# A change to a kernel

A Trainium2 kernel in raw Bass. Each change is traced through the code before it is run; then its result is given, and at the end why.

## The inputs

From the reference program:

~~~python
D_MODEL = 1024
BATCH = 1
SEQ = 512
DEPTH = 1
MIX_WIDTH = 512
RG_BLOCKS = 8
RG_BLOCK = MIX_WIDTH // RG_BLOCKS
RG_C = 8.0
CONV_WIDTH = 4
SB_HEADS = 8
SB_HEAD_DIM = MIX_WIDTH // SB_HEADS
Q_BLOCK = 128
HG_HEADS = 4
HG_KEY_DIM = MIX_WIDTH // HG_HEADS
HG_VAL_DIM = MIX_WIDTH // HG_HEADS
HG_CHUNK = 64
D_FF = 4 * D_MODEL
N_BRANCH = 3
N_NORMS = 4
EPS = 1e-6
LB_FLOOR = 1e-30
IN_WIDTHS = (MIX_WIDTH,) * 8 + (D_MODEL,) * 3
D_IN = 8 * MIX_WIDTH + 3 * D_MODEL
kernel_name = "hybrid_rglru_stickbreak_hgrn2_trunk"
_drawn_inputs = setup_inputs
def setup_inputs(seed: int = 0) -> dict:
    key = jax.random.key(seed)
    ks = jax.random.split(key, 20)
    f32 = jnp.float32
    nrm = lambda k, s: jax.random.normal(k, s, f32)
    x = nrm(ks[0], (BATCH, SEQ, D_MODEL))
    ln_gains = 1.0 + 0.02 * nrm(ks[1], (DEPTH, N_NORMS, D_MODEL))
    w_in = nrm(ks[2], (DEPTH, D_MODEL, D_IN)) * D_MODEL ** -0.5
    conv_w = nrm(ks[3], (DEPTH, CONV_WIDTH, MIX_WIDTH)) * CONV_WIDTH ** -0.5
    conv_b = 0.01 * nrm(ks[4], (DEPTH, MIX_WIDTH))
    rg_w_a = nrm(ks[5], (DEPTH, RG_BLOCKS, RG_BLOCK, RG_BLOCK)) * RG_BLOCK ** -0.5
    rg_b_a = 0.01 * nrm(ks[6], (DEPTH, MIX_WIDTH))
    rg_w_x = nrm(ks[7], (DEPTH, RG_BLOCKS, RG_BLOCK, RG_BLOCK)) * RG_BLOCK ** -0.5
    rg_b_x = 0.01 * nrm(ks[8], (DEPTH, MIX_WIDTH))
    u = jax.random.uniform(ks[9], (DEPTH, MIX_WIDTH), f32, minval=0.9, maxval=0.999)
    p = u ** (1.0 / RG_C)
    rg_lambda = jnp.log(p) - jnp.log1p(-p)
    lb_logits = 0.1 * nrm(ks[10], (DEPTH, MIX_WIDTH))
    hgrn_norm = 1.0 + 0.02 * nrm(ks[11], (DEPTH, HG_VAL_DIM))
    w_branch = nrm(ks[12], (DEPTH, N_BRANCH, MIX_WIDTH, D_MODEL)) * MIX_WIDTH ** -0.5
    w_out = nrm(ks[13], (DEPTH, D_MODEL, D_MODEL)) * D_MODEL ** -0.5
    w_up = nrm(ks[14], (DEPTH, D_MODEL, D_FF)) * D_MODEL ** -0.5
    w_down = nrm(ks[15], (DEPTH, D_FF, D_MODEL)) * D_FF ** -0.5
    return {"x": x, "ln_gains": ln_gains, "w_in": w_in, "conv_w": conv_w, "conv_b": conv_b,
            "rg_w_a": rg_w_a, "rg_b_a": rg_b_a, "rg_w_x": rg_w_x, "rg_b_x": rg_b_x,
            "rg_lambda": rg_lambda, "lb_logits": lb_logits, "hgrn_norm": hgrn_norm,
            "w_branch": w_branch, "w_out": w_out, "w_up": w_up, "w_down": w_down}
def setup_inputs(seed=0):
    import zlib
    import numpy as np
    out = dict(_drawn_inputs(seed))
    spreads = {}
    factors = {}
    for name, (base, spread) in spreads.items():
        noise = np.random.default_rng([zlib.crc32(name.encode()), seed]).standard_normal(out[name].shape)
        drawn = base * np.exp(spread * noise) if base else spread * noise
        out[name] = __import__('jax').numpy.asarray(drawn.astype(out[name].dtype))
    for name, factor in factors.items():
        out[name] = (out[name] * factor).astype(out[name].dtype)
    return out
~~~

## The kernel

This version passes the check below. Parts that the changes do not touch are left out, as marked.

~~~python
from contextlib import ExitStack
import concourse.bass as bass
from concourse import mybir
F32 = mybir.dt.float32
F32R = mybir.dt.float32r
I8 = mybir.dt.int8
ALU = mybir.AluOpType
ACT = mybir.ActivationFunctionType
P = 128
RAW = 4
MRAW = 4
RING = 8
EPS = 1e-6
LB_FLOOR = 1e-30
RG_C = 8.0
EXP_SET = "exp_and_others"
EXP_LN_SET = "natural_log_exp_and_others"
SIGMOID_SET = "sigmoid_and_others"
SILU_SET = "silu_and_others"
SQRT_SET = "sqrt_and_others"
GROUPS = [
    ("tok", 6),
# ... lines 23 to 32 left out
G_I, G_RG, G_Q, G_F, G_SQ, G_SK, G_SV = range(7)
G_GA = (7, 9)
G_GB = (11, 12)
G_G = 13
G_GC = (16, 17)
G_OUT = (20, 21)
RG_AT = 4 * G_RG
NS = 4 * len(GROUPS)
UNITS = [2 if kind == "br" else 4 for kind, _ in GROUPS]
FIRST_UNIT = [sum(UNITS[:g]) for g in range(len(GROUPS) + 1)]
NU = FIRST_UNIT[-1]
OWNER = [g for g, n in enumerate(UNITS) for _ in range(n)]
BY_ACT = {G_I, G_SQ, G_SK, G_SV, *G_OUT}
HG_AT = [16 + 4 * h for h in range(4)]
ATT_Z = (33, 36, 38, 40, 43, 45, 47, 49)
ATT_S = (36, 38, 40, 43, 45, 47, 49, 51)
ON_AT = 54
YC_AT = 64
LEVELS = (32, 16, 8, 4, 2, 1)
def split_slots():
    at = [[] for _ in range(NS)]
    for g in range(1, len(GROUPS)):
        for u in range(UNITS[g]):
            at[4 * (g - 1) + u * 4 // UNITS[g]].append(FIRST_UNIT[g] + u)
    for u in range(4):
        at[NS - 4 + u].append(NU + u)
    return at
def trunk(nc, x, ln_gains, w_in, conv_w, conv_b, rg_w_a, rg_b_a, rg_w_x, rg_b_x,
          rg_lambda, lb_logits, hgrn_norm, w_branch, w_out, w_up, w_down, out):
    _, S, D = x.shape
    W = conv_b.shape[1]
    FF = w_up.shape[2]
    assert (S, D, W, FF) == (512, 1024, 512, 4096)
    NF = FF // 1024
    SPLIT_AT = split_slots()
# ... lines 68 to 74 left out
    def unit_source(U):
        g = OWNER[U]
        u = U - FIRST_UNIT[g]
        kind, what = GROUPS[g]
        if kind == "br":
            return wbr_v[what[0], what[1], u]
        return wout_v[what, u] if kind == "out" else win_v[what, u]
    with ExitStack() as ctx:
        def sb(name, shape, dt=F32):
            return ctx.enter_context(nc.sbuf_tensor(name, shape, dt))
        def sem(name):
            return ctx.enter_context(nc.semaphore(name))
# ... lines 87 to 90 left out
        yhi = sb("yhi", [P, 8, 512], F32R)
        ylo = sb("ylo", [P, 8, 512], F32R)
        raw = sb("raw", [P, RAW, 2, 512])
        arena = sb("arena", [P, 18944])
        def at(col, *dims):
            n = 1
            for d in dims:
                n *= d
            ap = arena[:, col:col + n]
            if len(dims) == 2:
                ap = ap.rearrange("p (a b) -> p a b", b=dims[1])
            return ap
        XPW = 515
        rg_xp = at(0, 4, XPW)
        rg_xc = at(14336, 4, 512)
        rg_m = at(8192, 4, 512)
        rg_u = at(10240, 4, 512)
        rg_a = at(16896, 4, 512)
        rg_wa = at(16384, 4, 128)
        rg_wx = at(5632, 4, 128)
        hg_b = at(0, 4, 512)
        hg_k = at(2048, 4, 512)
        hg_q = at(4096, 4, 512)
        hg_v = at(6144, 4, 512)
        lev_q = [at(12288, 512), at(12800, 512)]
        lev_k = [at(13312, 512), at(13824, 512)]
        attn_t = at(14336, 4, 128)
        qb = at(14848, 512)
        kdt = at(15360, 4, 128)
        states = at(15872, 7, 128)
        f_t = at(12288, 4, 512)
        sb_v = at(16896, 4, 512)
        sb_q = at(8192, 4, 512)
        sb_k = at(10240, 4, 512)
# ... lines 125 to 151 left out
        scan_keep = sb("scan_keep", [P, 512])
        NPAR = 36
# ... lines 154 to 167 left out
        pmain = ctx.enter_context(nc.psum_tensor("pmain", [P, 2, 512], F32))
        pside = ctx.enter_context(nc.psum_tensor("pside", [P, 6, 512], F32))
# ... lines 170 to 184 left out
        act_free, dve_free = sem("act_free"), sem("dve_free")
# ... lines 186 to 192 left out
        mean_ready, half_sum, half_mean = sem("mean_ready"), sem("half_sum"), sem("half_mean")
        gain0_ready = sem("gain0_ready")
        xn_ready, xn_t, h_hi, h_lo = sem("xn_ready"), sem("xn_t"), sem("h_hi"), sem("h_lo")
        rg_conv, rg_gate, rg_sig, rg_tanh, rg_exp, rg_ix, rg_a2 = (
            sem(n) for n in ("rg_conv", "rg_gate", "rg_sig", "rg_tanh", "rg_exp", "rg_ix", "rg_a2"))
        rg_mult2, rg_mult, rg_out, ya_hi, ya_lo = (
            sem(n) for n in ("rg_mult2", "rg_mult", "rg_out", "ya_hi", "ya_lo"))
        q_sig, f_ln, f_abs, f_lse, f_k, b_ready = (
            sem(n) for n in ("q_sig", "f_ln", "f_abs", "f_lse", "f_k", "b_ready"))
        lev_d, lev_e, lev_qe, lev_ke, lev_p, lev_m = (sem(f"lev_{n}") for n in ("d", "e", "qe", "ke", "p", "m"))
        kd_t, kd_ready, kv_done, st_ready, o_done, o_ready = (
            sem(n) for n in ("kd_t", "kd_ready", "kv_done", "st_ready", "o_done", "o_ready"))
# ... lines 205 to 214 left out
        def free_count(s):
            mine = (s // 4) in BY_ACT
            n = sum(1 for r in range(s + 1) if ((r // 4) in BY_ACT) == mine)
            return (act_free if mine else dve_free), n
        LAST = "last round"
        def rnd(f):
            return NF - 1 if f is LAST else f
        def mlp_tile(f, k):
            if type(f) is int and f == 0 and k in (2, 3):
                return pside[:, 4 + k - 2, :]
            return pmain[:, (NS + k) % 2]
        DVE_FREE0 = sum(1 for r in range(NS) if (r // 4) not in BY_ACT)
        def hi_of(t):
            return t.bitcast(F32)
        def halves(buf, m):
            v = buf.rearrange("p (b two m) -> p b two m", two=2, m=m)
            return v[:, :, 0, :], v[:, :, 1, :]
        @block.sync
        def _(sp):
            def load_unit(U):
                if U >= RAW:
                    sp.wait_ge(w_lo, U - RAW + 1)
                sp.dma_start(raw[:, U % RAW], unit_source(U)).then_inc(raw_in[U % RAW], 16)
            def load_x(t):
                sp.dma_start(xin[:, t], x_v[t]).then_inc(x_in[t], 16)
# ... lines 240 to 282 left out
        def _(pool):
            count = [0]
            def step(ins):
                count[0] += 1
                ins.then_inc(pool_step, 1)
                pool.wait_ge(pool_step, count[0])
            g = nc.gpsimd
            g.memset(epsb[:], EPS)
# ... lines 291 to 296 left out
            step(g.affine_select(out=ntri[:], in_=ntri[:], compare_op=ALU.is_ge, fill=0.0, base=0,
                                 pattern=[[-1, P]], channel_multiplier=1))
            step(g.memset(scan_keep[:], 1.0))
            g.memset(scan_keep[:].rearrange("p (c n) -> p c n", n=64)[:, :, 0:1], 0.0).then_inc(const_ready, 1)
            g.memset(rg_wa, 0.0)
            g.memset(rg_wx, 0.0).then_inc(rgw_zero, 1)
            step(g.memset(masks[:], 0))
            for l, m in enumerate(LEVELS):
                second = masks[:, l, :].rearrange("p (b two m) -> p b two m", two=2, m=m)[:, :, 1, :]
                nb = P // (2 * m)
                step(g.memset(second, 1))
                step(g.affine_select(out=second, in_=second, compare_op=ALU.is_ge, fill=0.0, base=0,
                                     pattern=[[-2 * m, nb], [0, m]], channel_multiplier=1))
                last = g.affine_select(out=second, in_=second, compare_op=ALU.is_ge, fill=0.0, base=m - 1,
                                       pattern=[[2 * m, nb], [0, m]], channel_multiplier=-1)
                if l < len(LEVELS) - 1:
                    step(last)
            last.then_inc(const_ready, 1)
            def level_k(h, p):
                if h == 0 and p == 0:
                    pool.wait_ge(f_k, 4)
                    pool.wait_ge(b_ready, 4)
                for i in range(2):
                    r = 2 * p + i
                    if r == 0:
                        continue
                    pool.wait_ge(lev_e, 7 * h + r)
                    if r >= 3:
                        pool.wait_ge(lev_p, 7 * h + r - 1)
                    elif h:
                        pool.wait_ge(lev_p, 7 * h)
                        pool.wait_ge(kd_t, h)
                    if r == 7:
                        g.tensor_tensor(lev_k[i], hg_k[:, h], lev_q[i], ALU.mult).then_inc(lev_ke, 1)
                    else:
                        first = [halves(b, LEVELS[r - 1])[0] for b in (lev_k[i], hg_k[:, h], lev_q[i])]
                        g.tensor_tensor(*first, ALU.mult).then_inc(lev_ke, 1)
            def causal(buf, done):
                diag = buf[:, 0:1152].rearrange("p (b n) -> p b n", n=128)[:, 0:9:4, :]
                g.affine_select(out=diag, in_=diag, compare_op=ALU.is_gt, fill=0.0, base=0,
                                pattern=[[0, 3], [1, P]], channel_multiplier=-1)
                g.affine_select(out=buf[:, 896:1024], in_=buf[:, 896:1024], compare_op=ALU.is_gt, fill=0.0,
                                base=0, pattern=[[1, P]], channel_multiplier=-1).then_inc(done, 1)
            for s in range(NS):
                kind, what = GROUPS[s // 4]
                if kind == "br" and what[0]:
                    d = 4 * what[1] + s % 4
                    pool.wait_ge(*free_count(s))
                    g.tensor_tensor(merged[d], merged[d], br_t[d % 2], ALU.add).then_inc(merged_sum, 1)
                if RG_AT + 2 <= s < RG_AT + 6:
                    j = s - RG_AT - 2
                    pool.wait_ge(rg_sig, 2 * j + 2)
                    g.tensor_tensor(rg_u[:, j], rg_u[:, j], rg_xc[:, j], ALU.mult).then_inc(rg_ix, 1)
                if s == RG_AT + 6:
                    pool.wait_ge(rg_exp, 4)
                    pool.wait_ge(rg_ix, 4)
                    g.tensor_tensor(rg_xc, rg_a, rg_a, ALU.mult).then_inc(rg_a2, 1)
                for h, b in enumerate(HG_AT):
                    if b <= s < b + 4:
                        level_k(h, s - b)
                for a in range(8):
                    if s == ATT_S[a]:
                        pool.wait_ge(w_exp, a + 1)
                        causal(stick[a % 2], w_ready)
                for a in range(8):
                    if s == ATT_Z[a]:
                        pool.wait_ge(sp_ready, a + 1)
                        causal(stick[a % 2], sp_masked)
            pool.wait_ge(xn_t, 8)
            g.memset(o4, 0.0).then_inc(sum_zero, 1)
        @block.scalar
        def _(act):
            a_ = nc.scalar
            n = {}
            def mark(ins, s):
                n[s.name] = n.get(s.name, 0) + 1
                ins.then_inc(s, 1)
                n["last"] = (s, n[s.name])
            def after():
                act.wait_ge(*n["last"])
            def step(ins):
                mark(ins, act_step)
            def split_hi(U):
                act.wait_ge(raw_in[U % RAW], 16 * (U // RAW + 1))
                if U >= RING:
                    act.wait_ge(tile_done, 4 * (OWNER[U - RING] + 1))
                mark(a_.activation(whi[:, U % RING], raw[:, U % RAW], ACT.Copy), w_hi)
            def split_hi_mlp(f, u):
                act.wait_ge(mraw_in[u % MRAW], 64 * f + 16 * (u // MRAW + 1))
                act.wait_ge(tile_done, 16 * f + (NS + 4 * (u // 4) - 4))
                a_.activation(whi[:, (NU + u) % RING], mraw[:, u % MRAW], ACT.Copy).then_inc(w_hi, 1)
            loaded = [None]
            def tables(name):
                if loaded[0] != name:
                    a_.preload_act_table_set(name)
                    loaded[0] = name
            def mean_root(t, rest=None):
                mark(a_.activation(ss[:, t:t + 1], ss[:, t:t + 1], ACT.Sqrt, scale=1.0 / D,
                                   bias=epsb[:] if rest is None else rest), rms_done)
            def round_t(dst, t, bank):
                src = pside[:, bank:bank + 2, :].rearrange("p a (b n) -> p (a b) n", n=P)
                mark(a_.activation(dst[:, :, t * P:(t + 1) * P], src, ACT.Copy), h_hi)
            def second_mean(t):
                act.wait_ge(mean_ready, t + 1)
                step(a_.activation(sq, x1[:, t], ACT.Square, accum_out=ss[:, t:t + 1]))
                after()
                mean_root(t)
# ... lines 404 to 416 left out
            def channel_constants():
                act.wait_ge(par_ready, 1)
                tables(EXP_LN_SET)
                step(a_.activation(ca, c_lam, ACT.Abs))
                after()
                step(a_.activation(ca, ca, ACT.Exp, scale=-1.0))
                after()
                mark(a_.activation(ca, ca, ACT.Ln, bias=1.0), chan_a)
                act.wait_ge(chan_d, 2)
                mark(a_.activation(ln1mlb, cb, ACT.Ln, bias=1.0, scale=-1.0), chan_a)
                act.wait_ge(chan_d, 3)
                mark(a_.activation(lnlb, cc, ACT.Ln), chan_a)
            def rg_sigmoids(j):
                act.wait_ge(rg_gate, j + 1)
                tables(SIGMOID_SET)
                mark(a_.activation(rg_a[:, j], ph[0], ACT.Sigmoid, bias=c_ba[:, j:j + 1]), rg_sig)
                r_there = n["last"]
                mark(a_.activation(rg_u[:, j], ph[1], ACT.Sigmoid, bias=c_bx[:, j:j + 1]), rg_sig)
                if j == 0:
                    act.wait_ge(chan_d, 1)
                act.wait_ge(*r_there)
                mark(a_.activation(rg_m[:, j], rg_a[:, j], ACT.Tanh, scale=c8n[:, j:j + 1]), rg_tanh)
            def forget_gate(first, second):
                tables(EXP_LN_SET)
                if first is not None:
                    a = f_t[:, first]
                    act.wait_ge(tile_done, 4 * G_F + first + 1)
                    step(a_.activation(a, pmain[:, first % 2], ACT.Abs))
                    a_there = n["last"]
                if second is not None:
                    b = f_t[:, second]
                    act.wait_ge(*free_count(4 * G_F + second))
                    mark(a_.activation(b, hg_b[:, second], ACT.Abs, bias=ln_diff[:, second:second + 1]), f_abs)
                    b_there = n["last"]
                if first is not None:
                    act.wait_ge(*a_there)
                    step(a_.activation(a, a, ACT.Exp, scale=-1.0))
                    a_there = n["last"]
                if second is not None:
                    act.wait_ge(*b_there)
                    step(a_.activation(b, b, ACT.Exp, scale=-1.0))
                    b_there = n["last"]
                if first is not None:
                    act.wait_ge(*a_there)
                    mark(a_.activation(a, a, ACT.Ln, bias=1.0), f_ln)
                if second is not None:
                    act.wait_ge(*b_there)
                    mark(a_.activation(b, b, ACT.Ln, bias=1.0), f_lse)
                    mark(a_.activation(hg_k[:, second], hg_k[:, second], ACT.Exp, scale=-1.0,
                                       bias=ln1mlb[:, second:second + 1]), f_k)
            def level_exp(h, p):
                for i in range(2):
                    r = 2 * p + i
                    if r == 0:
                        continue
                    act.wait_ge(lev_d, 7 * h + r)
                    if r == 7:
                        mark(a_.activation(lev_q[i], lev_q[i], ACT.Exp, scale=-1.0), lev_e)
                    else:
                        first, second = halves(lev_q[i], LEVELS[r - 1])
                        a_.activation(first, first, ACT.Exp, scale=-1.0)
                        mark(a_.activation(second, second, ACT.Exp), lev_e)
                if p == 3:
                    if h:
                        act.wait_ge(o_done, h)
                        act.wait_ge(st_ready, 7 * h)
                    step(a_.activation(dec[:], hg_b[:, h].rearrange("p (c n) -> p c n", n=64)[:, :, 63], ACT.Exp))
                    mark(a_.activation(qb, hg_b[:, h], ACT.Exp), kd_ready)
            for s in range(NS):
# ... lines 486 to 488 left out
                        split_hi(U)
                    else:
                        split_hi_mlp(0, U - NU)
                if s == 4 * G_F + 4:
                    forget_gate(None, 3)
                for h, b in enumerate(HG_AT):
                    if b <= s < b + 4:
                        level_exp(h, s - b)
                ps = pmain[:, s % 2]
                if g in BY_ACT or g == G_Q:
                    act.wait_ge(tile_done, s + 1)
                if g == G_Q:
                    tables(SIGMOID_SET)
                    mark(a_.activation(hg_q[:, j], ps, ACT.Sigmoid), q_sig)
                if RG_AT + 2 <= s < RG_AT + 6:
                    rg_sigmoids(s - RG_AT - 2)
                if s == RG_AT + 5:
                    tables(EXP_LN_SET)
                    act.wait_ge(rg_tanh, 4)
                    for j4 in range(4):
                        mark(a_.activation(rg_a[:, j4], rg_a[:, j4], ACT.Exp, scale=c8[:, j4:j4 + 1]), rg_exp)
# ... lines 510 to 515 left out
                if g == G_SQ:
                    act.wait_ge(ya_lo, 1)
                    mark(a_.activation(sb_q[:, j], ps, ACT.Copy, scale=0.125), act_free)
                if g == G_SK:
                    mark(a_.activation(sb_k[:, j], ps, ACT.Copy), act_free)
                if g == G_SV:
                    mark(a_.activation(sb_v[:, j], ps, ACT.Copy), act_free)
                if s == RG_AT + 7:
                    act.wait_ge(rg_mult2, 2)
                    tables(SQRT_SET)
                    mark(a_.activation(rg_m, rg_m, ACT.Sqrt), rg_mult)
                if s == RG_AT + 10:
                    act.wait_ge(rg_out, 4)
                    mark(a_.activation(yhi[:, 0:4], rg_m, ACT.Copy), ya_hi)
                for h, b in enumerate(HG_AT):
                    if s == b + 3:
# ... lines 532 to 534 left out
                        mark(a_.activation(kdt, pside[:, 0, :].rearrange("p (a b) -> p a b", b=P), ACT.Copy), kd_ready)
                for a in range(8):
                    if s == ATT_S[a]:
                        act.wait_ge(suf_done, a + 1)
                        tables(EXP_LN_SET)
                        mark(a_.activation(stick[a % 2], pz[:, 0:1280], ACT.Exp), w_exp)
                        if a % 2:
                            act.wait_ge(av_done, a + 1)
                            mark(a_.activation(yhi[:, 4 + a // 2], pyb, ACT.Copy), yb_hi)
                for a in range(8):
                    if s == ATT_Z[a]:
                        buf = stick[a % 2]
                        act.wait_ge(z_done, a + 1)
                        tables(EXP_LN_SET)
                        if a >= 2:
                            act.wait_ge(av_done, a - 1)
                        elif a == 0:
                            act.wait_ge(lev_p, 28)
                            act.wait_ge(kd_t, 4)
# ... lines 554 to 559 left out
                        mark(a_.activation(buf, buf, ACT.Ln, bias=1.0), sp_ln)
                for k, gg in enumerate((*G_GA, *G_GB, *G_GC)):
                    if s == 4 * gg + 3:
                        act.wait_ge(dve_free, free_count(s)[1])
                        buf = gates[k]
                        tables(SIGMOID_SET)
                        mark(a_.activation(buf, buf, ACT.Sigmoid), gate_ready)
                if s == 4 * G_G + 3:
                    act.wait_ge(dve_free, free_count(s)[1])
                    tables(SILU_SET)
                    mark(a_.activation(hg_g, hg_g, ACT.Silu), g_ready)
                if s == ON_AT:
                    act.wait_ge(o_ready, 4)
# ... lines 573 to 615 left out
            def mlp(f, g):
                for j in range(4):
# ... lines 618 to 627 left out
                    elif f is LAST:
                        half = g - 2
                        act.wait_ge(dve_free, DVE_FREE0 + 8 * (NF - 1) + 4 * half + j + 1)
                        part = o4[:, j, 512 * half:512 * half + 512]
                        if half == 0:
# ... lines 633 to 647 left out
        def _(dve):
            v = nc.vector
            n = {}
            def mark(ins, s):
                n[s.name] = n.get(s.name, 0) + 1
                ins.then_inc(s, 1)
                n["last"] = (s, n[s.name])
            def after():
                dve.wait_ge(*n["last"])
            def step(ins):
                mark(ins, dve_step)
            def split_lo(U):
                dve.wait_ge(w_hi, U + 1)
                mark(v.tensor_tensor(wlo[:, U % RING], raw[:, U % RAW], whi[:, U % RING].bitcast(F32), ALU.subtract), w_lo)
            def split_lo_mlp(f, u):
                dve.wait_ge(w_hi, 16 * f + (NU + u + 1))
                v.tensor_tensor(wlo[:, (NU + u) % RING], mraw[:, u % MRAW],
                                whi[:, (NU + u) % RING].bitcast(F32), ALU.subtract).then_inc(w_lo, 1)
            def take(dst, s):
                dve.wait_ge(tile_done, s + 1)
                mark(v.tensor_copy(dst, pmain[:, s % 2]), dve_free)
            def half_to_mean(t, n_sums):
                dve.wait_ge(half_sum, n_sums)
                mark(v.tensor_scalar(ms_half[:, t:t + 1], ss_half[:, t:t + 1], 1.0 / D, EPS, ALU.mult, ALU.add), half_mean)
            def norm_scale(dst, src, t, gain, done):
                step(v.reciprocal(rstd[:, t:t + 1], ss[:, t:t + 1]))
                after()
                mark(v.scalar_tensor_tensor(dst, src, rstd[:, t:t + 1], gain, ALU.mult, ALU.mult), done)
            def rest_t(hi, lo, t, bank):
                src = pside[:, bank:bank + 2, :].rearrange("p a (b n) -> p (a b) n", n=P)
                mark(v.tensor_tensor(lo[:, :, t * P:(t + 1) * P], src, hi[:, :, t * P:(t + 1) * P].bitcast(F32),
                                     ALU.subtract), h_lo)
# ... lines 680 to 692 left out
            def channel_constants():
                dve.wait_ge(par_t, 1)
                mark(v.tensor_copy(par[:], ph[0][:, 0:NPAR]), par_ready)
                after()
                dve.wait_ge(chan_a, 1)
                step(v.tensor_scalar(cb, c_lam, 0.0, None, ALU.min))
                after()
                step(v.tensor_tensor(ca, ca, cb, ALU.subtract))
                after()
                step(v.tensor_scalar(c8n, ca, RG_C, None, ALU.mult))
                mark(v.tensor_scalar(c8, ca, -RG_C, None, ALU.mult), chan_d)
                after()
                step(v.tensor_tensor(cb, c_lb, c_lb, ALU.subtract))
                after()
                step(v.tensor_scalar(cc, cb, 1.0, None, ALU.add))
                after()
                mark(v.tensor_tensor(cb, cc, cc, ALU.subtract), chan_d)
                after()
                mark(v.tensor_scalar(cc, cb, LB_FLOOR, 2.0 ** 50, ALU.max, ALU.mult), chan_d)
                dve.wait_ge(chan_a, 3)
                mark(v.tensor_scalar(lnlb, lnlb, -50.0 * 0.6931471805599453, None, ALU.add), chan_d)
                after()
                mark(v.tensor_tensor(ln_diff, ln1mlb, lnlb, ALU.subtract), chan_d)
                step(v.memset(rg_xp[:, :, 0:3], 0.0))
                after()
            def forget_gate_first(h):
                ps = pmain[:, h % 2]
                dve.wait_ge(f_ln, h + 1)
                step(v.scalar_tensor_tensor(hg_b[:, h], ps, 0.0, f_t[:, h], ALU.min, ALU.subtract))
                mark(v.scalar_tensor_tensor(hg_k[:, h], ps, 0.0, f_t[:, h], ALU.max, ALU.add), dve_free)
            def forget_gate_second(h):
                dve.wait_ge(f_abs, h + 1)
                step(v.tensor_scalar(hg_b[:, h], hg_b[:, h], ln1mlb[:, h:h + 1], lnlb[:, h:h + 1], ALU.add, ALU.max))
                after()
                dve.wait_ge(f_lse, h + 1)
                step(v.tensor_tensor(f_t[:, h], f_t[:, h], hg_b[:, h], ALU.add))
                after()
                mark(v.tensor_tensor_scan(hg_b[:, h], scan_keep[:], f_t[:, h], 0.0, ALU.mult, ALU.add), b_ready)
            def level_prep(h, p):
                for i in range(2):
                    r = 2 * p + i
                    if r == 0:
                        continue
                    if 8 * h + r >= 2:
                        prev = 8 * h + r - 2
                        if prev % 8:
                            dve.wait_ge(lev_ke, 7 * (prev // 8) + prev % 8)
                        if prev % 8 not in (0, 7):
                            dve.wait_ge(lev_p, 7 * (prev // 8) + prev % 8 + 1)
                    if r == 7:
                        b64 = hg_b[:, h].rearrange("p (c n) -> p c n", n=64)
                        mark(v.tensor_tensor(lev_q[i].rearrange("p (c n) -> p c n", n=64), b64,
                                             b64[:, :, 63:64].to_broadcast((P, 8, 64)), ALU.subtract), lev_d)
                    else:
                        m = LEVELS[r - 1]
                        bb = hg_b[:, h].rearrange("p (c n) -> p c n", n=2 * m)
                        mark(v.tensor_tensor(lev_q[i].rearrange("p (c n) -> p c n", n=2 * m), bb,
                                             bb[:, :, m - 1:m].to_broadcast((P, S // (2 * m), 2 * m)),
                                             ALU.subtract), lev_d)
                for i in range(2):
                    r = 2 * p + i
                    if r in (0, 7):
                        continue
                    dve.wait_ge(lev_e, 7 * h + r)
                    dst = halves(lev_q[i], LEVELS[r - 1])[1]
                    mark(v.tensor_tensor(dst, halves(hg_q[:, h], LEVELS[r - 1])[1], dst, ALU.mult), lev_qe)
                if p == 3:
                    dve.wait_ge(kd_ready, 2 * h + 1)
                    mark(v.tensor_tensor(qb, hg_q[:, h], qb, ALU.mult), lev_qe)
            def merged_rest(d):
                dve.wait_ge(merged_hi, d + 1)
                mark(v.tensor_tensor(hlo[:, d], merged[d], hhi[:, d].bitcast(F32), ALU.subtract), merged_lo)
# ... lines 765 to 781 left out
            for s in range(NS):
                g, j = divmod(s, 4)
                for U in SPLIT_AT[s]:
                    split_lo(U) if U < NU else split_lo_mlp(0, U - NU)
                if s == RG_AT + 11:
                    dve.wait_ge(ya_hi, 1)
                    mark(v.tensor_tensor(ylo[:, 0:4], rg_m, yhi[:, 0:4].bitcast(F32), ALU.subtract), ya_lo)
                if s == 4 * G_F + 4:
                    forget_gate_second(3)
                for h, b in enumerate(HG_AT):
                    if b <= s < b + 4:
                        if s == HG_AT[0]:
                            dve.wait_ge(*free_count(4 * G_Q + 3))
                            dve.wait_ge(const_ready, 3)
                            dve.wait_ge(b_ready, 4)
                        level_prep(h, s - b)
                ps = pmain[:, s % 2]
                if s == 3:
                    channel_constants()
                if g == G_RG:
# ... lines 802 to 813 left out
                if g == G_F:
                    if j == 0:
                        dve.wait_ge(const_ready, 2)
                    forget_gate_first(j)
                    if j:
                        forget_gate_second(j - 1)
                if s == RG_AT + 7:
                    dve.wait_ge(rg_a2, 1)
                    mark(v.scalar_tensor_tensor(rg_m, rg_xc, 1.0, rg_m, ALU.add, ALU.mult), rg_mult2)
                    after()
                    mark(v.tensor_scalar(rg_m, rg_m, 0.0, None, ALU.max), rg_mult2)
                if s == RG_AT + 8:
                    dve.wait_ge(rg_mult, 1)
                    step(v.memset(rg_m[:, :, 0:1], 1.0))
# ... lines 828 to 834 left out
                for h, b in enumerate(HG_AT):
                    if b <= s < b + 4:
                        level_merge(h, s - b)
                    if s == b + 4:
# ... lines 839 to 841 left out
                        for c in range(7):
# ... lines 843 to 845 left out
                            else:
                                after()
                                mark(v.scalar_tensor_tensor(states[:, c], states[:, c - 1], dec[:, c:c + 1], kv,
                                                            ALU.mult, ALU.add), st_ready)
                    if s == b + 5:
                        dve.wait_ge(o_done, h + 1)
                        mark(v.tensor_copy(hg_v[:, :, h * P:(h + 1) * P], pyb.rearrange("p (a b) -> p a b", b=P)), o_ready)
                for k, gg in enumerate((*G_GA, *G_GB, *G_GC)):
                    if g == gg:
                        if gg == G_GA[0] and j in (0, 3):
                            dve.wait_ge(lev_ke, 21 if j == 0 else 28)
                        if gg == G_GC[1] and j == 0:
                            dve.wait_ge(z_done, 8)
# ... lines 859 to 912 left out
                if g == G_OUT[1]:
# ... lines 914 to 926 left out
                    if j != 2:
                        dve.wait_ge(rms_done, (6, 8, None, 12)[j])
                        norm_scale(o4[:, j], x1[:, j], j, gain2, xn_ready)
            for t in (2, 3):
                dve.wait_ge(h_hi, 4 + t + 1)
                rest_t(yhi, ylo, t, 2 * (t % 2))
            def mlp(f, g):
                if g == 2:
                    dve.wait_ge(sum_zero, 1)
                for j in range(4):
# ... lines 937 to 939 left out
                    if g < 2:
# ... lines 941 to 943 left out
                        v.scalar_tensor_tensor(hid[k % 2], mlp_tile(f, k), 0.0, relu[k % 2],
                                               ALU.max, ALU.mult).then_inc(hid_done, 1)
                        dve.wait_ge(hid_hi, 8 * rnd(f) + (k + 1))
                        v.tensor_tensor(hlo[:, k], hid[k % 2], hhi[:, k].bitcast(F32), ALU.subtract).then_inc(hid_lo, 1)
                    else:
                        half = g - 2
                        part = o4[:, j, 512 * half:512 * half + 512]
                        dve.wait_ge(tile_done, 16 * rnd(f) + (NS + k + 1))
                        v.tensor_tensor(part, part, mlp_tile(f, k), ALU.add).then_inc(dve_free, 1)
                        if f is LAST and half == 0:
                            half_to_mean(j, 4 + j + 1)
# ... lines 955 to 971 left out
        def _(pe):
            mm = nc.tensor.matmul
            def product(dst, left, right, k, last_k):
                mm(dst, left[0], right[0], start=(k == 0), stop=False)
                mm(dst, left[0], right[1], start=False, stop=False)
                return mm(dst, left[1], right[0], start=False, stop=(k == last_k))
            def ring(U0, k):
                U = (U0 + k // 2) % RING
                return whi[:, U, k % 2], wlo[:, U, k % 2]
            def transposes(src, dst_bank, nk):
                for k in range(nk):
                    last = nc.tensor.transpose(pside[:, dst_bank + k // 4, (k % 4) * P:(k % 4 + 1) * P],
                                               src[:, k * P:(k + 1) * P], ident[:])
                return last
# ... lines 986 to 990 left out
            def h_tile(t):
                pe.wait_ge(xn_ready, t + 1)
                if t >= 2:
                    pe.wait_ge(h_lo, t - 1)
                transposes(xn[t % 2], 2 * (t % 2), 8).then_inc(xn_t, 1)
            def main(s):
# ... lines 997 to 1003 left out
                for k in range(nk):
                    if j == 0 and k % 2 == 0:
                        pe.wait_ge(w_lo, FIRST_UNIT[g] + k // 2 + 1)
                    if kind == "out" and s == 4 * G_OUT[0]:
                        pe.wait_ge(merged_lo, k + 1)
# ... lines 1009 to 1019 left out
            def rg_gates(j):
                pe.wait_ge(rg_conv, j + 1)
                if j == 0:
                    pe.wait_ge(rgw_in, 64)
                    pe.wait_ge(par_ready, 1)
                else:
                    pe.wait_ge(rg_sig, 2 * j)
                mm(ph[0], rg_wa[:, j], rg_xc[:, j], start=True, stop=True)
                mm(ph[1], rg_wx[:, j], rg_xc[:, j], start=True, stop=True).then_inc(rg_gate, 1)
            def levels(h, p):
                for i in range(2):
                    r = 2 * p + i
                    if r == 7:
                        pe.wait_ge(lev_ke, 7 * h + 7)
                        if h:
                            pe.wait_ge(kd_ready, 2 * h)
                        transposes(lev_k[1], 0, 4).then_inc(kd_t, 1)
                        continue
                    if r == 0:
                        pe.wait_ge(b_ready, h + 1)
                        pe.wait_ge(f_k, h + 1)
                        pe.wait_ge(*free_count(4 * G_Q + 3))
                        kk, qq = hg_k[:, h], hg_q[:, h]
                    else:
                        pe.wait_ge(lev_ke, 7 * h + r)
                        pe.wait_ge(lev_qe, 7 * h + r)
                        kk, qq = lev_k[i], lev_q[i]
                    if h == 0 and r < 2:
                        pe.wait_ge(rg_sig, 8)
                    else:
                        pe.wait_ge(lev_m, 7 * h + max(r - 1, 0))
                    for t in range(4):
                        c = slice(t * P, (t + 1) * P)
                        dst, tok = ph[i][:, c], qq[:, c]
                        if r:
                            dst, tok = (halves(b, LEVELS[r - 1])[1] for b in (dst, tok))
                        last = mm(dst, kk[:, c], tok, start=True, stop=True)
                    last.then_inc(lev_p, 1)
# ... lines 1058 to 1073 left out
            def state_products(h):
                pe.wait_ge(st_ready, 7 * (h + 1))
                pe.wait_ge(lev_qe, 7 * (h + 1))
                for c in range(1, 8):
                    rows = slice(64 * (c % 2), 64 * (c % 2) + 64)
                    last = mm(pyb[rows, (c // 2) * P:(c // 2 + 1) * P], qb[:, 64 * c:64 * c + 64],
                              states[:, c - 1], start=False, stop=(c == 7), skip_group_check=True)
                last.then_inc(o_done, 1)
            Z_AT = (0, 512, 1024, 896)
            def att_z(a):
                rows = slice(64 * (a % 2), 64 * (a % 2) + 64)
                if a == 0:
                    pe.wait_ge(act_free, free_count(4 * G_SV + 3)[1])
                    pe.wait_ge(st_ready, 28)
                    pe.wait_ge(kd_ready, 8)
                else:
                    pe.wait_ge(w_exp, a)
                for b in (0, 1, 3, 2):
                    last = mm(pz[:, Z_AT[b]:Z_AT[b] + S - P * b], sb_k[rows, a // 2, b * P:(b + 1) * P],
                              sb_q[rows, a // 2, b * P:S], start=(b != 3), stop=False, skip_group_check=True)
                last.then_inc(z_done, 1)
            def att_suffix(a):
                pe.wait_ge(sp_masked, a + 1)
                sp_ = stick[a % 2]
                for b in range(4):
                    for c in range(b, 4):
                        last = mm(pz[:, Z_AT[b] + P * (c - b):Z_AT[b] + S - P * b],
                                  ntri[:] if c == b else nones[:], sp_[:, Z_AT[c]:Z_AT[c] + S - P * c],
                                  start=False, stop=(c == 3), skip_group_check=True)
                last.then_inc(suf_done, 1)
            def att_out(a):
                pe.wait_ge(w_ready, a + 1)
                if a == 0:
                    pe.wait_ge(o_ready, 4)
                elif a % 2 == 0:
                    pe.wait_ge(yb_lo, a // 2)
                rows = slice(64 * (a % 2), 64 * (a % 2) + 64)
                for b in range(4):
                    last = mm(pyb[rows, b * P:S], sb_v[:, b, 64 * a:64 * a + 64],
                              stick[a % 2][:, Z_AT[b]:Z_AT[b] + S - P * b],
                              start=(b == 0), stop=(b == 3), skip_group_check=True)
                last.then_inc(av_done, 1)
            def h2_tile(t):
                pe.wait_ge(xn_ready, 4 + t + 1)
                if t >= 2:
                    pe.wait_ge(h_lo, 4 + t - 1)
                transposes(o4[:, t], 2 * (t % 2), 8).then_inc(xn_t, 1)
            for s in range(NS):
                if s == 4 * 8:
                    pe.wait_ge(ya_lo, 1)
                if GROUPS[s // 4] == ("br", (1, 0)) and s % 4 == 0:
                    pe.wait_ge(yb_lo, 4)
# ... lines 1126 to 1144 left out
                for h, b in enumerate(HG_AT):
                    if b <= s < b + 4:
                        levels(h, s - b)
                    if s == b + 5:
                        state_products(h)
                for a in range(8):
                    if s == ATT_S[a]:
# ... lines 1152 to 1163 left out
            def mlp(f, g):
                for j in range(4):
                    k = 4 * g + j
                    if k in (0, 1):
                        pe.wait_ge(dve_free, 8 * rnd(f) + (DVE_FREE0 - 1 + k))
                    elif k < 10:
                        pe.wait_ge(hid_done, 8 * rnd(f) + (k - 1))
                    else:
                        pe.wait_ge(dve_free, 8 * rnd(f) + (DVE_FREE0 + k - 9))
                    dst = mlp_tile(f, k)
                    for kt in range(8):
# ... lines 1175 to 1207 left out
_INS = ["x", "ln_gains", "w_in", "conv_w", "conv_b", "rg_w_a", "rg_b_a", "rg_w_x", "rg_b_x", "rg_lambda",
        "lb_logits", "hgrn_norm", "w_branch", "w_out", "w_up", "w_down"]
def kernel(**inputs):
# ... lines 1211 to 1216 left out
    for name in _INS:
        a = _np.ascontiguousarray(inputs[name])
        arrays[f"in_{name}"] = a
        args.append(nc.dram_tensor(f"in_{name}", a.shape, _mybir.dt.from_np(a.dtype), kind="ExternalInput").ap())
    shape = inputs["x"].shape
    args.append(nc.dram_tensor("out_x", shape, _mybir.dt.float32, kind="ExternalOutput").ap())
# ... lines 1223 to 1226 left out
~~~

## The check

Each version is built for the chip and then run in the instruction-level simulator with its race detector on. The run must end, and the outputs must be finite and agree with the reference within bounds. A version can fail by a data race, a semaphore race, a deadlock, NaN or inf, wrong values, a read of memory that it has not written, or a refusal by the build. The simulator fills memory that was never written with NaN and refuses most reads of bytes that still belong to an earlier tile.

## Change 1, to the kernel above

~~~diff
--- before.py
+++ after.py
@@ -44,6 +44,7 @@
 OWNER = [g for g, n in enumerate(UNITS) for _ in range(n)]
 BY_ACT = {G_I, G_SQ, G_SK, G_SV, *G_OUT}
 HG_AT = [16 + 4 * h for h in range(4)]
+HG_OUT = [21, 25, 29, 34]
 ATT_Z = (33, 36, 38, 40, 43, 45, 47, 49)
 ATT_S = (36, 38, 40, 43, 45, 47, 49, 51)
 ON_AT = 54
@@ -52,8 +53,14 @@
 def split_slots():
     at = [[] for _ in range(NS)]
     for g in range(1, len(GROUPS)):
+        after_branch = UNITS[g] == 4 and UNITS[g - 1] == 2
+        before = UNITS[g] == 2 and UNITS[g + 1] == 4 if g + 1 < len(GROUPS) else False
         for u in range(UNITS[g]):
-            at[4 * (g - 1) + u * 4 // UNITS[g]].append(FIRST_UNIT[g] + u)
+            if after_branch:
+                slot = 4 * (g - 2) + 2 + u if u < 2 else 4 * (g - 1) + u - 2
+            else:
+                slot = 4 * (g - 1) + (u if before else u * 4 // UNITS[g])
+            at[slot].append(FIRST_UNIT[g] + u)
     for u in range(4):
         at[NS - 4 + u].append(NU + u)
     return at
@@ -118,7 +125,7 @@
         qb = at(14848, 512)
         kdt = at(15360, 4, 128)
         states = at(15872, 7, 128)
-        f_t = at(12288, 4, 512)
+        f_t = [lev_q[0], lev_k[0]] * 2
         sb_v = at(16896, 4, 512)
         sb_q = at(8192, 4, 512)
         sb_k = at(10240, 4, 512)
@@ -193,8 +200,8 @@
         mean_ready, half_sum, half_mean = sem("mean_ready"), sem("half_sum"), sem("half_mean")
         gain0_ready = sem("gain0_ready")
         xn_ready, xn_t, h_hi, h_lo = sem("xn_ready"), sem("xn_t"), sem("h_hi"), sem("h_lo")
-        rg_conv, rg_gate, rg_sig, rg_tanh, rg_exp, rg_ix, rg_a2 = (
-            sem(n) for n in ("rg_conv", "rg_gate", "rg_sig", "rg_tanh", "rg_exp", "rg_ix", "rg_a2"))
+        rg_conv, rg_gate, rg_sig, rg_tanh, rg_exp, rg_ix = (
+            sem(n) for n in ("rg_conv", "rg_gate", "rg_sig", "rg_tanh", "rg_exp", "rg_ix"))
         rg_mult2, rg_mult, rg_out, ya_hi, ya_lo = (
             sem(n) for n in ("rg_mult2", "rg_mult", "rg_out", "ya_hi", "ya_lo"))
         q_sig, f_ln, f_abs, f_lse, f_k, b_ready = (
@@ -314,6 +321,8 @@
             last.then_inc(const_ready, 1)
             def level_k(h, p):
                 if h == 0 and p == 0:
+                    pool.wait_ge(f_k, 1)
+                if h == 0 and p == 1:
                     pool.wait_ge(f_k, 4)
                     pool.wait_ge(b_ready, 4)
                 for i in range(2):
@@ -327,6 +336,8 @@
                         pool.wait_ge(lev_p, 7 * h)
                         pool.wait_ge(kd_t, h)
                     if r == 7:
+                        g.tensor_tensor(lev_k[i], hg_k[:, h], lev_q[i], ALU.mult).then_inc(lev_ke, 1)
+                    elif h == 0 and r == 1:
                         g.tensor_tensor(lev_k[i], hg_k[:, h], lev_q[i], ALU.mult).then_inc(lev_ke, 1)
                     else:
                         first = [halves(b, LEVELS[r - 1])[0] for b in (lev_k[i], hg_k[:, h], lev_q[i])]
@@ -347,10 +358,6 @@
                     j = s - RG_AT - 2
                     pool.wait_ge(rg_sig, 2 * j + 2)
                     g.tensor_tensor(rg_u[:, j], rg_u[:, j], rg_xc[:, j], ALU.mult).then_inc(rg_ix, 1)
-                if s == RG_AT + 6:
-                    pool.wait_ge(rg_exp, 4)
-                    pool.wait_ge(rg_ix, 4)
-                    g.tensor_tensor(rg_xc, rg_a, rg_a, ALU.mult).then_inc(rg_a2, 1)
                 for h, b in enumerate(HG_AT):
                     if b <= s < b + 4:
                         level_k(h, s - b)
@@ -427,8 +434,8 @@
                 act.wait_ge(chan_d, 3)
                 mark(a_.activation(lnlb, cc, ACT.Ln), chan_a)
             def rg_sigmoids(j):
+                tables(SIGMOID_SET)
                 act.wait_ge(rg_gate, j + 1)
-                tables(SIGMOID_SET)
                 mark(a_.activation(rg_a[:, j], ph[0], ACT.Sigmoid, bias=c_ba[:, j:j + 1]), rg_sig)
                 r_there = n["last"]
                 mark(a_.activation(rg_u[:, j], ph[1], ACT.Sigmoid, bias=c_bx[:, j:j + 1]), rg_sig)
@@ -439,12 +446,14 @@
             def forget_gate(first, second):
                 tables(EXP_LN_SET)
                 if first is not None:
-                    a = f_t[:, first]
+                    a = f_t[first]
                     act.wait_ge(tile_done, 4 * G_F + first + 1)
+                    if first >= 2:
+                        act.wait_ge(b_ready, first - 1)
                     step(a_.activation(a, pmain[:, first % 2], ACT.Abs))
                     a_there = n["last"]
                 if second is not None:
-                    b = f_t[:, second]
+                    b = f_t[second]
                     act.wait_ge(*free_count(4 * G_F + second))
                     mark(a_.activation(b, hg_b[:, second], ACT.Abs, bias=ln_diff[:, second:second + 1]), f_abs)
                     b_there = n["last"]
@@ -489,11 +498,11 @@
                         split_hi(U)
                     else:
                         split_hi_mlp(0, U - NU)
-                if s == 4 * G_F + 4:
-                    forget_gate(None, 3)
                 for h, b in enumerate(HG_AT):
                     if b <= s < b + 4:
                         level_exp(h, s - b)
+                if s == 4 * G_F + 4:
+                    forget_gate(None, 3)
                 ps = pmain[:, s % 2]
                 if g in BY_ACT or g == G_Q:
                     act.wait_ge(tile_done, s + 1)
@@ -521,8 +530,8 @@
                 if g == G_SV:
                     mark(a_.activation(sb_v[:, j], ps, ACT.Copy), act_free)
                 if s == RG_AT + 7:
+                    tables(SQRT_SET)
                     act.wait_ge(rg_mult2, 2)
-                    tables(SQRT_SET)
                     mark(a_.activation(rg_m, rg_m, ACT.Sqrt), rg_mult)
                 if s == RG_AT + 10:
                     act.wait_ge(rg_out, 4)
@@ -535,8 +544,8 @@
                         mark(a_.activation(kdt, pside[:, 0, :].rearrange("p (a b) -> p a b", b=P), ACT.Copy), kd_ready)
                 for a in range(8):
                     if s == ATT_S[a]:
+                        tables(EXP_LN_SET)
                         act.wait_ge(suf_done, a + 1)
-                        tables(EXP_LN_SET)
                         mark(a_.activation(stick[a % 2], pz[:, 0:1280], ACT.Exp), w_exp)
                         if a % 2:
                             act.wait_ge(av_done, a + 1)
@@ -544,8 +553,8 @@
                 for a in range(8):
                     if s == ATT_Z[a]:
                         buf = stick[a % 2]
+                        tables(EXP_LN_SET)
                         act.wait_ge(z_done, a + 1)
-                        tables(EXP_LN_SET)
                         if a >= 2:
                             act.wait_ge(av_done, a - 1)
                         elif a == 0:
@@ -560,13 +569,13 @@
                         mark(a_.activation(buf, buf, ACT.Ln, bias=1.0), sp_ln)
                 for k, gg in enumerate((*G_GA, *G_GB, *G_GC)):
                     if s == 4 * gg + 3:
+                        tables(SIGMOID_SET)
                         act.wait_ge(dve_free, free_count(s)[1])
                         buf = gates[k]
-                        tables(SIGMOID_SET)
                         mark(a_.activation(buf, buf, ACT.Sigmoid), gate_ready)
                 if s == 4 * G_G + 3:
+                    tables(SILU_SET)
                     act.wait_ge(dve_free, free_count(s)[1])
-                    tables(SILU_SET)
                     mark(a_.activation(hg_g, hg_g, ACT.Silu), g_ready)
                 if s == ON_AT:
                     act.wait_ge(o_ready, 4)
@@ -718,16 +727,16 @@
             def forget_gate_first(h):
                 ps = pmain[:, h % 2]
                 dve.wait_ge(f_ln, h + 1)
-                step(v.scalar_tensor_tensor(hg_b[:, h], ps, 0.0, f_t[:, h], ALU.min, ALU.subtract))
-                mark(v.scalar_tensor_tensor(hg_k[:, h], ps, 0.0, f_t[:, h], ALU.max, ALU.add), dve_free)
+                step(v.scalar_tensor_tensor(hg_b[:, h], ps, 0.0, f_t[h], ALU.min, ALU.subtract))
+                mark(v.scalar_tensor_tensor(hg_k[:, h], ps, 0.0, f_t[h], ALU.max, ALU.add), dve_free)
             def forget_gate_second(h):
                 dve.wait_ge(f_abs, h + 1)
                 step(v.tensor_scalar(hg_b[:, h], hg_b[:, h], ln1mlb[:, h:h + 1], lnlb[:, h:h + 1], ALU.add, ALU.max))
                 after()
                 dve.wait_ge(f_lse, h + 1)
-                step(v.tensor_tensor(f_t[:, h], f_t[:, h], hg_b[:, h], ALU.add))
-                after()
-                mark(v.tensor_tensor_scan(hg_b[:, h], scan_keep[:], f_t[:, h], 0.0, ALU.mult, ALU.add), b_ready)
+                step(v.tensor_tensor(f_t[h], f_t[h], hg_b[:, h], ALU.add))
+                after()
+                mark(v.tensor_tensor_scan(hg_b[:, h], scan_keep[:], f_t[h], 0.0, ALU.mult, ALU.add), b_ready)
             def level_prep(h, p):
                 for i in range(2):
                     r = 2 * p + i
@@ -783,18 +792,19 @@
                 g, j = divmod(s, 4)
                 for U in SPLIT_AT[s]:
                     split_lo(U) if U < NU else split_lo_mlp(0, U - NU)
-                if s == RG_AT + 11:
-                    dve.wait_ge(ya_hi, 1)
-                    mark(v.tensor_tensor(ylo[:, 0:4], rg_m, yhi[:, 0:4].bitcast(F32), ALU.subtract), ya_lo)
-                if s == 4 * G_F + 4:
-                    forget_gate_second(3)
                 for h, b in enumerate(HG_AT):
                     if b <= s < b + 4:
                         if s == HG_AT[0]:
                             dve.wait_ge(*free_count(4 * G_Q + 3))
                             dve.wait_ge(const_ready, 3)
+                            dve.wait_ge(b_ready, 1)
+                        if s == HG_AT[0] + 1:
                             dve.wait_ge(b_ready, 4)
                         level_prep(h, s - b)
+                if s == 4 * G_F + 4:
+                    forget_gate_second(3)
+                    dve.wait_ge(ya_hi, 1)
+                    mark(v.tensor_tensor(ylo[:, 0:4], rg_m, yhi[:, 0:4].bitcast(F32), ALU.subtract), ya_lo)
                 ps = pmain[:, s % 2]
                 if s == 3:
                     channel_constants()
@@ -817,8 +827,11 @@
                     forget_gate_first(j)
                     if j:
                         forget_gate_second(j - 1)
-                if s == RG_AT + 7:
-                    dve.wait_ge(rg_a2, 1)
+                if s == RG_AT + 6:
+                    dve.wait_ge(rg_exp, 4)
+                    dve.wait_ge(rg_ix, 4)
+                    step(v.tensor_tensor(rg_xc, rg_a, rg_a, ALU.mult))
+                    after()
                     mark(v.scalar_tensor_tensor(rg_m, rg_xc, 1.0, rg_m, ALU.add, ALU.mult), rg_mult2)
                     after()
                     mark(v.tensor_scalar(rg_m, rg_m, 0.0, None, ALU.max), rg_mult2)
@@ -847,7 +860,7 @@
                                 after()
                                 mark(v.scalar_tensor_tensor(states[:, c], states[:, c - 1], dec[:, c:c + 1], kv,
                                                             ALU.mult, ALU.add), st_ready)
-                    if s == b + 5:
+                    if s == HG_OUT[h]:
                         dve.wait_ge(o_done, h + 1)
                         mark(v.tensor_copy(hg_v[:, :, h * P:(h + 1) * P], pyb.rearrange("p (a b) -> p a b", b=P)), o_ready)
                 for k, gg in enumerate((*G_GA, *G_GB, *G_GC)):
@@ -1145,7 +1158,7 @@
                 for h, b in enumerate(HG_AT):
                     if b <= s < b + 4:
                         levels(h, s - b)
-                    if s == b + 5:
+                    if s == HG_OUT[h]:
                         state_products(h)
                 for a in range(8):
                     if s == ATT_S[a]:
~~~

### Trace

1. Hunks in order.
- `HG_OUT = [21, 25, 29, 34]`: slots of `state_products` and the `pyb` copy-out.
- `split_slots`: moves weight splits around "br" groups.
- `f_t = [lev_q[0], lev_k[0]] * 2`: four 512-column buffers become two at 12288 and 13312.
- Semaphore `rg_a2` is dropped.
- Pool `level_k`: waits split over p = 0 and p = 1, and a full-width product for h = 0, r = 1. Pool's `rg_a * rg_a` is removed.
- ACT: `tables` calls move before waits; `f_t[...]` indexing; a `b_ready` wait for first >= 2; `level_exp` precedes `forget_gate(None, 3)` at s = 16.
- DVE: `f_t[...]` indexing; at s = 16 `level_prep` precedes `forget_gate_second(3)` and the `ylo` subtraction, which moves from slot 15; the square moves to slot 10.
- DVE and PE: `HG_OUT` replaces `b + 5`.

2. `HG_OUT`: heads 0 to 2 keep b + 5 (21, 25, 29); head 3 moves from 33 to 34. `att_out(0)`, at slot 36 or later, waits `o_ready` 4, and the DVE copy waits `o_done` 4. For `pyb` that closes. Whether `stick` shares columns with `qb` or `states` lies in left-out lines and is not judged.

3. `split_slots`: is the unit order still rising? The printed indices make group 8 two units (32, 33) and group 9 four (34 to 37). Group 8 goes to 28, 29; group 9 to 30, 31, 32, 33; group 10 to 36, 37; group 11 to 38 to 41. If 14, 15, 18 and 19 are the other branch groups, group 15 goes to 56, 57, group 16 to 58 to 61, group 19 to 72, 73 and group 20 to 74 to 77. The order rises. Ring reuse: U = 34 at slot 30 needs the group of U = 26 (group 6), `tile_done` 28; U = 36 at slot 32 needs group 7, `tile_done` 32; U = 40 at slot 38 needs group 8, 36. Each count is met by tiles before that slot, so no cycle comes from here.

4. `f_t` reuse: can ACT overwrite `f_t[0]` for first = 2 before the scan for h = 0 has read it? The writer is `step(a_.activation(a, pmain[:, first % 2], ACT.Abs))` after `act.wait_ge(b_ready, first - 1)`, that is `b_ready` 1, raised by that scan. For first = 3 it waits 2, the scan of h = 1, which used `f_t[1]`. DVE runs `forget_gate_second(0)` at s = 13 and `forget_gate_second(1)` at s = 14, ahead of these needs. The reuse is ordered and has no cycle.

5. `f_t` against the levels: at s = 16 `level_prep(0, 0)` handles only r = 1, writing `lev_q[1]` at 12800. ACT's `forget_gate(None, 3)` uses `lev_k[0]` at 13312; these are disjoint. r = 2 writes `lev_q[0]` at s = 17 after `b_ready` 4, and Pool writes `lev_k[0]` after `f_k` 4 and `b_ready` 4. `lev_k[0]`'s second halves hold finite data from `f_t[3]`. But `lev_k[1]` (13824) is no longer covered by the old 2048-column `f_t`. PE reads all 128 columns per block in `mm(dst, kk[:, c], tok, ...)`, so the unwritten half would have been a fault; the full-width product for h = 0, r = 1 fills it. That fill needs its own check.

6. The full-width product, h = 0, p = 0, i = 1, r = 1, m = `LEVELS[0]` = 32. Pool: `pool.wait_ge(f_k, 1)`, `pool.wait_ge(lev_e, 1)`, then `g.tensor_tensor(lev_k[i], hg_k[:, h], lev_q[i], ALU.mult)`. It reads all 512 columns of `lev_q[1]`, including columns 32 to 63 of every 64. Earlier it read only `halves(...)[0]`.

DVE, same r: `dve.wait_ge(lev_e, 7 * h + r)`, also 1, then `dst = halves(lev_q[i], LEVELS[r - 1])[1]` and `tensor_tensor(dst, halves(hg_q[:, h], ...)[1], dst, ALU.mult)` with `lev_qe`. This writes exactly columns 32 to 63 of each 64 of `lev_q[1]`.

Does any wait order Pool's read against DVE's write? Both are released by the same `lev_e` increment. Pool's branch for r = 1, h = 0 skips the `r >= 3` wait and the `elif h` wait, and never waits on `lev_qe`. DVE's wait on `lev_ke` for `prev` = 1 occurs only when r = 3 is prepared, at s = 17, after the write. PE waits on both, `pe.wait_ge(lev_ke, ...)` and `pe.wait_ge(lev_qe, ...)`, and it is downstream of both. The engines are independent processors that only semaphores synchronise, as the Trainium skill says in its architecture overview, and any port contention with VectorE is arbitration, not a dependency.

So the write and read of 256 columns are unordered. For r = 7 the full width is harmless, since DVE does `if r in (0, 7): continue`. r = 1 has no such exemption.

7. Would values go wrong? Either order leaves finite values in the second-half keys. The `LEVELS` masks, which look built to drop such keys, make a value failure less likely, but the race does not depend on the numbers.

8. Removed `rg_a2`: its waits `rg_exp` 4 and `rg_ix` 4 move to DVE at s = 10. ACT issues the four exps at s = 9 after `rg_tanh` 4, so `rg_m` is complete as well. Pool's last `rg_ix` is at s = 9. `step(...)` with `after()` orders the square before its reader. ACT's sqrt waits `rg_mult2` 2 at s = 11. Both operands are SBUF float32 on DVE, which is legal.

9. s = 16 cycle check: DVE `level_prep` raises `lev_d` 1 after `b_ready` 1; ACT `level_exp` raises `lev_e` 1; DVE raises `lev_qe`, then waits `f_abs` 4, which ACT issues next. ACT's later wait on `ya_lo` 1 is met after `forget_gate_second(3)`, whose `f_lse` ACT has already raised; `ya_hi` came at s = 14. No cycle.

10. Table moves ahead of waits only change when a set is loaded; every activation at those places still follows its own `tables` call.

11. Ranking: step 6 is the one established fault. It is met at slot 16, and no semaphore orders it on any schedule. The unseen `stick` placement in step 2 comes later. The forecast is a data race on the second halves of `lev_q[1]` between Pool's read and DVE's write.

Verdict before the run: it fails with a data race (chance of passing: 5 in 100).

### Result

The version failed with a data race.

~~~text
RaceCondition: Single-core race (core 0)
READ(arena) without proper synchronization with prior op WRITE(arena) which is DVE instruction #97, but this READ is only synchronized with DVE instructions through #96.
Prior Instruction I-1856 : DVE TensorTensor wait:S[lev_e]>=1 out=[dt.float32@arena_set+12832:[[18944, 128], [64, 8], [1, 32]]] in=[dt.float32@arena_set+4128:[[18944, 128], [64, 8], [1, 32]], dt.float32@arena_set+12832:[[18944, 128], [64, 8], [1, 32]]] op=AluOpType.mult  update:S[lev_qe]++1
Current Instruction I-447 :  PL TensorTensor wait:S[lev_e]>=1 out=[dt.float32@arena_set+13824:[[18944, 128], [1, 512]]] in=[dt.float32@arena_set+2048:[[18944, 128], [1, 512]], dt.float32@arena_set+12800:[[18944, 128], [1, 512]]] op=AluOpType.mult  update:S[lev_ke]++1
~~~

## Trying a fix

Step 6 found it: Pool's I-447 reads all 512 columns at arena 12800, DVE's I-1856 writes its second halves at 12832, and both wait only `lev_e` 1. DVE's write must wait for `lev_ke` 1, which keeps the fill of `lev_k[1]`.

~~~diff
--- before.py
+++ after.py
@@ -764,4 +764,6 @@
                         continue
                     dve.wait_ge(lev_e, 7 * h + r)
+                    if h == 0 and r == 1:
+                        dve.wait_ge(lev_ke, 1)
                     dst = halves(lev_q[i], LEVELS[r - 1])[1]
                     mark(v.tensor_tensor(dst, halves(hg_q[:, h], LEVELS[r - 1])[1], dst, ALU.mult), lev_qe)
~~~

Pool raises `lev_ke` 1 on completing the full-width product, so DVE's write follows the read. That product needs only `f_k` 1 and `lev_e` 1, both raised without this DVE instruction, so no cycle arises. Other Pool level products read first halves, or r = 7, where DVE skips the in-place multiply. The remaining risk is a second fault: head 3's later slot 34, or buffers placed in left-out lines. The printed arena layout makes those less likely. Chance of passing: 85 in 100.

The patched version passed the check.

The run confirms that the wait for `lev_ke` 1 ends the race and closes no cycle in the simulator; the patched version was not run on a chip. It cures the fault and keeps the change whole, giving up one overlap: DVE's r = 1 multiply of head 0 no longer runs beside Pool's product. Pool could instead fill the second halves from `hg_k[:, 0]`, which DVE is not writing there; that was not tried. No hunk was tested alone.

## Why change 1 failed

The deciding rule is that only semaphores order the engines, which the Trainium skill's architecture overview states; two waits on one count order nothing between their holders. Before the change Pool took the `first` halves only, disjoint from DVE's write.

On a chip the same pair is unordered, so Pool could read q-multiplied values. Whether the result would be harmed is unclear: the masking that should drop second-half keys is likely in the left-out `level_merge`.

The trace in hindsight. The forecast before the run was right, and step 6 decided it. Step 5 rightly saw why the full-width product was added, and the patched version keeps that product. Steps 2 and 3 rested partly on left-out lines (the place of `stick`, the full `GROUPS` list), and step 7 guessed from the names of `masks` and `LEVELS`. The patched version keeps every hunk of the change and passes, so the doubts in steps 2 and 3 are settled for the simulator's check.

To carry over. When an instruction is widened from part of a buffer to all of it, check the newly covered columns against every conflicting access by another engine that no wait orders against it; two accesses released by the same semaphore count are one such case. Here the old half-width access was itself the protection.
